# A change to a kernel

A Trainium2 kernel in raw Bass. Each change is traced through the code before it is run; then its result is given, and at the end why.

## The inputs

From the reference program:

~~~python
D_MODEL = 1024
BATCH = 1
SEQ = 512
DEPTH = 2
HEAD_DIM = 64
N_HEADS_A = D_MODEL // (2 * HEAD_DIM)
N_HEADS_B = D_MODEL // (2 * HEAD_DIM)
N_KV_B = N_HEADS_B // 4
N_HEADS_C = D_MODEL // HEAD_DIM
WINDOW_B = 128
DILATION_PAIRS = ((128, 1), (512, 4), (2048, 16))
BLOCK = 128
D_FF = 4 * D_MODEL
EPS = 1e-6
EVEN_IN_WIDTH = 3 * N_HEADS_A * HEAD_DIM + N_HEADS_B * HEAD_DIM + 2 * N_KV_B * HEAD_DIM
EVEN_MIX_WIDTH = (N_HEADS_A + N_HEADS_B) * HEAD_DIM
ODD_IN_WIDTH = 3 * N_HEADS_C * HEAD_DIM + N_HEADS_C
ODD_MIX_WIDTH = N_HEADS_C * HEAD_DIM
CHUNK = 64
MEM_LEN = 256
N_A_LAYERS = DEPTH // 2
N_B_LAYERS = DEPTH - N_A_LAYERS
MEM_HEADS = 4
MEM_HEAD_DIM = 64
MEM_W = MEM_HEADS * MEM_HEAD_DIM
MAIN_W = D_MODEL - MEM_W
CONV_W = MAIN_W
CONV_K = 3
DIFF_HEAD_DIM = 64
DIFF_HEADS = MAIN_W // (2 * DIFF_HEAD_DIM)
DIFF_QK = DIFF_HEADS * DIFF_HEAD_DIM
ROPE_DIM = DIFF_HEAD_DIM // 4
ROPE_THETA = 500000.0
D_FF_2 = 4 * D_MODEL
Q_BLOCK = 128
SUBLN_EPS = 1e-5
def setup_inputs(seed=0):
    out = dict(first_inputs(seed))
    for name, value in second_inputs(seed + 1).items():
        if name != "x":
            out[name + "_2"] = value
    return out
def setup_inputs(seed=0):
    import zlib
    import numpy as np
    out = dict(_drawn_inputs(seed))
    spreads = {}
    factors = {'g_mix': 4.006,
     'a_q_gain': 8.0,
     'a_k_gain': 8.0,
     'b_q_gain': 8.0,
     'b_k_gain': 8.0,
     'c_q_gain': 8.0,
     'c_k_gain': 8.0,
     'norm_mix_2': 4.42,
     'norm_mlp_2': 29.199,
     'b_q_norm_2': 200.0,
     'b_lam_2': 7.976,
     'b_subln_2': 200.0,
     'kv_norm_2': 200.0,
     'k_norm_2': 200.0,
     'mem_norm_2': 38.057,
     'mem_q_norm_2': 51.21,
     'mem_k_norm_2': 36.452,
     'b_sinks': 64.0}
    for name, (base, spread) in spreads.items():
        noise = np.random.default_rng([zlib.crc32(name.encode()), seed]).standard_normal(out[name].shape)
        drawn = base * np.exp(spread * noise) if base else spread * noise
        out[name] = __import__('jax').numpy.asarray(drawn.astype(out[name].dtype))
    for name, factor in factors.items():
        out[name] = (out[name] * factor).astype(out[name].dtype)
    return out
~~~

## The kernel

This version passes the check below. Parts that the changes do not touch are left out, as marked.

~~~python
import numpy as np
import concourse.bass as bass
from concourse import mybir
from contextlib import ExitStack
F32 = mybir.dt.float32
F32R = mybir.dt.float32r
BF16 = mybir.dt.bfloat16
ALU = mybir.AluOpType
ACT = mybir.ActivationFunctionType
AX = mybir.AxisListType
P = 128
D = 1024
SEQ = 512
MEM = 256
FF = 4096
KT = D // P
TB = SEQ // P
HD = 64
TILE = 512
EPS = 1e-6
SUBLN_EPS = 1e-5
BIG = 1e30
LAM_INIT = 0.8 - 0.6 * float(np.exp(-0.3 * 1))
RING = 8
PAIRS = 4
HALVES = 2
HID = FF // HALVES // P
C_IDENT, C_MEAN, C_DELTA, C_LOGW, C_WIN, C_TRI, C_CAUSAL, C_CHUNK, C_COS, C_SIN = (
    0, 128, 256, 768, 1280, 1536, 2048, 2176, 2304, 2336)
C_ALL = 2368
V_GAIN = {n: 8 * i for i, n in enumerate(
    ["mix0", "mix1", "mlp0", "mlp1", "mixb0", "mixb1", "mlpb0", "mlpb1", "kv", "mem"])}
V_CONV = 80
V_SUB = 98
V_HEAD = {n: 99 + HD * i for i, n in enumerate(
    ["aq", "ak", "bq", "bk", "cq", "ck", "dq", "dk", "mq0", "mq1", "mk0", "mk1"])}
V_SINK = 99 + 12 * HD
V_FORGET = V_SINK + 8
V_LAM = V_FORGET + 16
V_ALL = V_LAM + 256
DILATIONS = ((128, 1), (512, 4), (2048, 16))
# ... lines 42 to 51 left out
    near = p - np.arange(256)[None] + 128
# ... lines 53 to 60 left out
    for at, fn in ((C_COS, np.cos), (C_SIN, np.sin)):
        c[:, at:at + TB * half] = fn(ang).astype(np.float32).reshape(TB, P, half).transpose(1, 0, 2).reshape(P, -1)
    return c
class Group:
    def __init__(self, form, width=TILE, heads=0, gains=(), rope=0, qk=(), scale=1.0, v=None, t=None):
        self.form = form
        self.width = width
        self.slots = 8 if width == TILE else 4
        self.heads = heads
        self.gains = gains
        self.rope = rope
        self.qk = qk
        self.scale = scale
        self.v = v
        self.t = t
class Stage:
    def __init__(self, kind, **kw):
        self.kind = kind
        self.norm = kw.get("norm")
        self.groups = kw.get("groups", [])
        self.mem = kw.get("mem", False)
        self.rbc = kw.get("rbc", False)
        self.forget = kw.get("forget", False)
        self.heads = kw.get("heads", [])
        self.diff = kw.get("diff", False)
        self.z = kw.get("z", 0)
        self.last = kw.get("last", False)
class Head:
    def __init__(self, qs, ks, keys, v, tile=None, base=0, piece=None,
                 bias=None, slope=0.0, mask=None, sink=None, forget=None):
        self.qs, self.ks = qs, ks
        self.v = v
        self.tile, self.base = tile, base
        self.piece = piece
        self.bias, self.slope, self.mask, self.sink, self.forget = bias, slope, mask, sink, forget
        self.lo = [k[0] for k in keys]
        self.n = [P * (k[1] - k[0]) for k in keys]
        self.at_p = [sum(self.n[:i]) for i in range(TB)]
        last = max(k[1] for k in keys)
        self.queries = [[i for i, k in enumerate(keys) if k[0] <= j < k[1]] for j in range(last)]
        self.at_t = [P * sum(len(q) for q in self.queries[:j]) for j in range(last)]
MLP_TILES = 64
MLP_GROUPS = 6
TURN = dict(tile=MLP_TILES, group=MLP_GROUPS, free=24, stat=1, var=1, hid=HID, bc=1,
            rn=1)
def build(nc, w_all, w_f, x_t, mem_t, consts_d, vecs_d, out_t):
    ctx = ExitStack()
    with ctx:
        def sb(name, shape, dt=F32, where=ctx):
            return where.enter_context(nc.sbuf_tensor(name, shape, dt))
        def sem(name):
            return ctx.enter_context(nc.semaphore(name))
        xT = sb("xT", [P, KT, SEQ])
        stage_w = sb("stage_w", [P, PAIRS, 2, TILE])
        w_hi = sb("w_hi", [P, RING, TILE], F32R)
        w_lo = sb("w_lo", [P, RING, TILE], F32R)
        cst = sb("cst", [P, C_ALL])
        vec = sb("vec", [P, V_ALL])
        mem_kT = sb("mem_kT", [P, 2, 2, MEM])
        mem_v = sb("mem_v", [P, 2, 2, MEM])
        rms_bc = sb("rms_bc", [P, SEQ])
        ssum = sb("ssum", [P, SEQ])
        sqb = sb("sqb", [P, 2, SEQ])
        wf_in = sb("wf_in", [P, P])
        wf_hi = sb("wf_hi", [P, P], F32R)
        wf_lo = sb("wf_lo", [P, P], F32R)
        c_hi = sb("c_hi", [16, SEQ], F32R)
# ... lines 128 to 148 left out
        h_hi = sb("h_hi", [P, KT, SEQ], F32R)
        h_lo = sb("h_lo", [P, KT, SEQ], F32R)
        only = ExitStack()
        hid_hi = sb("hid_hi", [P, HID, SEQ], F32R, only)
        hid_lo = sb("hid_lo", [P, HID, SEQ], F32R, only)
        relu = sb("relu", [P, 2, SEQ], F32, only)
        hsq = sb("hsq", [P, 2, SEQ], F32, only)
        only.close()
        arena = sb("arena", [P, 18 * 1024])
        qT = arena[:, 0:4096].rearrange("p (j n) -> p j n", j=KT)
        kT = arena[:, 4096:8192].rearrange("p (j n) -> p j n", j=KT)
        vN = arena[:, 8192:12288].rearrange("p (b n) -> p b n", b=TB)
        vD = arena[:, 8192:11264].rearrange("p (b n) -> p b n", b=TB)
        uP = arena[:, 8192:8192 + 6 * 514].rearrange("p (j n) -> p j n", j=6)
# ... lines 163 to 168 left out
        ps = [ctx.enter_context(nc.psum_tensor(f"ps{i}", [P, 512], F32)) for i in range(8)]
# ... lines 170 to 173 left out
        s_whi = sem("s_whi")
        s_wlo = sem("s_wlo")
        s_used = sem("s_used")
        s_free = sem("s_free")
# ... lines 178 to 180 left out
        s_sqc = sem("s_sqc")
# ... lines 182 to 187 left out
        s_rbc = sem("s_rbc")
        s_t = sem("s_t")
        s_tr = sem("s_tr")
        s_tra = sem("s_tra")
        s_trv = sem("s_trv")
        s_score = sem("s_score")
        s_max = sem("s_max")
        s_prob = sem("s_prob")
        s_pn = sem("s_pn")
        s_pt = sem("s_pt")
        s_pta = sem("s_pta")
        s_ptv = sem("s_ptv")
        s_pv = sem("s_pv")
# ... lines 201 to 212 left out
        s_chi = sem("s_chi")
        s_clo = sem("s_clo")
        s_set = sem("s_set")
        s_seta = sem("s_seta")
        s_act = sem("s_act")
        s_dve = sem("s_dve")
        s_out = sem("s_out")
        def tiles(tensor, first, n):
            return [tensor[:, first + j, :] for j in range(n)]
        def v_to(first):
            return lambda b, w: vN[:, b, first:first + w]
        ATT = -(HD ** -0.5)
        stages = []
# ... lines 226 to 228 left out
        stages.append(Stage("proj", norm="mix0", groups=[
# ... lines 230 to 233 left out
            Group("N", v=v_to(0))]))
        def rows(tensor, tile, base):
            return tensor[base:base + HD, tile, :]
        causal = [(0, i + 1) for i in range(TB)]
        near = [(max(0, i - 1), i + 1) for i in range(TB)]
        slopes = [float(np.float32(2.0 ** (-8.0 * i / 16))) for i in range(1, 17)]
        def v_from(tensor, first, width=HD):
            return lambda j: tensor[:, j, first:first + width]
        heads = [Head([rows(qT, h // 2, HD * (h % 2))], [rows(kT, h // 2, HD * (h % 2))], causal,
                      v_from(vN, HD * h), h // 2, HD * (h % 2), bias="dilated", slope=slopes[8 + h])
                 for h in range(8)]
        heads += [Head([rows(qT, 4 + h % 4, HD * (h // 4))], [rows(kT, 4, HD * (h // 4))], near,
                       v_from(vN, 512 + HD * (h // 4)), 4 + h // 2, HD * (h % 2), bias="window",
                       slope=slopes[h], sink=h) for h in range(8)]
        stages.append(Stage("attn", heads=heads))
        stages.append(Stage("out"))
        stages.append(Stage("mlp", norm="mlp0"))
        stages.append(Stage("proj", norm="mix1", forget=True, groups=[
            Group("N", heads=8, gains=((0, 8, "cq"),), qk=tiles(qT, 0, 4), scale=ATT),
            Group("N", heads=8, gains=((0, 8, "cq"),), qk=tiles(qT, 4, 4), scale=ATT),
            Group("N", heads=8, gains=((0, 8, "ck"),), qk=tiles(kT, 0, 4)),
            Group("N", heads=8, gains=((0, 8, "ck"),), qk=tiles(kT, 4, 4)),
            Group("N", v=v_to(0)), Group("N", v=v_to(512))]))
        stages.append(Stage("attn", heads=[
            Head([rows(qT, h // 2, HD * (h % 2))], [rows(kT, h // 2, HD * (h % 2))], causal,
                 v_from(vN, HD * h), h // 2, HD * (h % 2), mask=causal_b, forget=h) for h in range(16)]))
        stages.append(Stage("out"))
        stages.append(Stage("mlp", norm="mlp1"))
        def memory_heads(layer):
            return [Head([rows(qT, 6 + h // 2, HD * (h % 2))],
                         [mem_kT[HD * (h % 2):HD * (h % 2) + HD, layer, h // 2, :]], [(0, 2)] * TB,
                         (lambda l, h: lambda j: mem_v[:, l, j, HD * h:HD * h + HD])(layer, h),
                         6 + h // 2, HD * (h % 2)) for h in range(4)]
        c_t = [("c", j) for j in range(6)] + [("h", j) for j in range(6)] + [("b", j) for j in range(6)]
        stages.append(Stage("proj", norm="mixb0", rbc=True, groups=[
            Group("T", t=c_t[0:4]),
            Group("N", width=256, heads=4, gains=((0, 4, "mq0"),), qk=tiles(qT, 6, 2), scale=ATT),
# ... lines 271 to 279 left out
            Group("N", heads=8, gains=((0, 8, "dk"),), rope=8, qk=tiles(kT, 0, 4)),
            Group("N", heads=4, gains=((0, 4, "dk"),), rope=4, qk=tiles(kT, 4, 2),
                  v=lambda b, w: vD[:, b, 0:w]),
            Group("N", v=lambda b, w: vD[:, b, 256:256 + w])]))
        stages.append(Stage("attn", diff=True, heads=[
            Head([rows(qT, 3 * n + h // 2, HD * (h % 2)) for n in range(2)],
                 [rows(kT, 3 * n + h // 2, HD * (h % 2)) for n in range(2)], causal,
                 v_from(vD, P * h, P), piece=h, mask=chunk_b) for h in range(6)] + memory_heads(1)))
        stages.append(Stage("out"))
        stages.append(Stage("mlp", norm="mlpb1", last=True))
        at = dict(tile=0, group=0, free=0, hin=0, sq=0, stat=0, var=0, bc=0, t=0, tra=0, trv=0, rn=0,
                  sm=0, unit=0, head=0, pt=0, pta=0, ptv=0, hid=0, tr=0)
        carry = None
        x_free = 0
        for n, s in enumerate(stages):
            s.prev, s.next = (stages[n - 1] if n else None), (stages[n + 1] if n + 1 < len(stages) else None)
            s.at = dict(at)
            s.carry = carry
# ... lines 298 to 325 left out
                        at["t"] += 1
                        at["tr"] += 1
                        at["tra"] += (len(g.qk) + 1) // 2
                        at["trv"] += len(g.qk) // 2
                assert not carry or stages[n + 1].kind == "proj"
            elif s.kind == "attn":
                for place, h in enumerate(s.heads):
                    h.sm0, h.unit0, h.idx, h.pt0 = at["sm"], at["unit"], at["head"], at["pt"]
                    h.copied = []
                    for j in range(len(h.queries)):
                        at["pt"] += 1
                        at["ptv" if j % 2 else "pta"] += 1
                        h.copied.append((s_ptv, at["ptv"]) if j % 2 else (s_pta, at["pta"]))
                    at["sm"] += TB * len(h.qs)
                    at["unit"] += TB
                    at["head"] += 1
                    if h.piece is None and h.base:
                        at["hin"] += 1
                        h.hin = at["hin"] + min(place + 2, s.z)
                at["hin"] += s.z
# ... lines 346 to 361 left out
        TOTAL = at["tile"]
        LOADED = TOTAL + 8
        assert LOADED == w_all.shape[0] * 2, (LOADED, w_all.shape)
        class Order:
            def __init__(self, eng, step):
                self.eng, self.step, self.n, self.last = eng, step, {}, None
            def do(self, ins, signal=None):
                self.last = signal or self.step
                ins.then_inc(self.last, 1)
                self.n[id(self.last)] = self.n.get(id(self.last), 0) + 1
            def sync(self):
                self.eng.wait_ge(self.last, self.n[id(self.last)])
        block = ctx.enter_context(nc.Block())
        @block.sync
        def _(sp):
            sp.dma_start(vec[:, 0:V_CONV], vecs_d[:, 0:V_CONV]).then_inc(s_in[1], 16)
            for q in range(PAIRS):
                sp.dma_start(stage_w[:, q], w_all[q]).then_inc(s_load[q], 16)
            sp.dma_start(vec[:, V_CONV:], vecs_d[:, V_CONV:]).then_inc(s_in[5], 16)
            sp.dma_start(wf_in[:], w_f).then_inc(s_in[4], 16)
            whole = LOADED // RING
            with sp.Fori(1, whole) as c:
                for q in range(PAIRS):
                    sp.wait_ge(s_wlo, c * RING + (2 * q + 2 - RING))
                    sp.dma_start(stage_w[:, q], w_all[c * PAIRS + q]).then_inc(s_load[q], 16)
            for q in range((LOADED - whole * RING) // 2):
                sp.wait_ge(s_wlo, (whole - 1) * RING + 2 * q + 2)
                sp.dma_start(stage_w[:, q], w_all[whole * PAIRS + q]).then_inc(s_load[q], 16)
            for n in range(KT):
                sp.wait_ge(s_free, at["free"] - 8 + n + 1)
                sp.dma_start(out_t[n * P:(n + 1) * P, :], xT[:, n, :]).then_inc(s_out, 16)
            sp.wait_ge(s_out, 16 * KT)
        @block.gpsimd
        def _(pool):
            def low(slot, ready):
                pool.wait_ge(s_whi, ready)
                nc.gpsimd.tensor_tensor(w_lo[:, slot], stage_w[:, slot // 2, slot % 2],
                                        w_hi[:, slot].bitcast(F32), ALU.subtract).then_inc(s_wlo, 1)
            whole = LOADED // RING
            with pool.Fori(0, whole) as c:
                for j in range(RING):
                    low(j, c * RING + (j + 1))
            for j in range(LOADED - whole * RING):
                low(j, whole * RING + j + 1)
        @block.tensor
        def _(pe):
            mm = nc.tensor.matmul
            passes = ((0, 0), (0, 1), (1, 0))
            def bank(group, b):
                return ps[4 * (group % 2) + b]
            def wait_weights(n, i=None, d=0):
                pe.wait_ge(s_wlo, n + 1 if i is None else i * d + (n + 1))
            def group_mm(s, g, k, slot, part, first, last):
                w = (w_hi, w_lo)
                h = (hid_hi, hid_lo) if s.mem else (h_hi, h_lo)
# ... lines 417 to 428 left out
            def stat_mm(s, to):
                ins = None
                for b in range(2 if s.mem else TB):
                    ins = mm(to[:, b:b + 1], ssum[:, b * P:(b + 1) * P], mean_w[:, 0:1], start=True, stop=True)
                ins.then_inc(s_stat, 1)
            def bc_mm(to):
                for b in range(TB):
                    ins = mm(to[:, b * P:(b + 1) * P], mean_w, rms_bc[:, b * P:(b + 1) * P],
                             start=True, stop=True)
                ins.then_inc(s_bc, 1)
            def transposes(g):
                pe.wait_ge(s_t, g.t0 + 1)
                pe.wait_ge(s_free, g.free0 + g.blocks)
                for c in range(len(g.qk)):
                    for b in range(g.blocks):
                        ins = nc.tensor.transpose(bank(g.grp, c)[:, b * P:(b + 1) * P],
                                                  tn[:, g.grp % 2, b, c * P:(c + 1) * P], ident)
                ins.then_inc(s_tr, 1)
            def proj(s):
                A = s.at
                other = s.groups[0].grp + 1
                for gi, g in enumerate(s.groups):
# ... lines 451 to 454 left out
                    if need:
                        pe.wait_ge(s_free, need)
                    if gi == 1:
                        pe.wait_ge(s_rn, A["rn"] + 1)
# ... lines 459 to 462 left out
                    if before and before.heads:
                        pe.wait_ge(s_tra, before.tra0 + (len(before.qk) + 1) // 2)
                        if len(before.qk) > 1:
                            pe.wait_ge(s_trv, before.trv0 + len(before.qk) // 2)
                    parts = TILE // g.width
                    for j in range(g.slots):
                        wait_weights(g.tile0 + j)
                        for part in range(parts):
# ... lines 471 to 473 left out
                            ins = group_mm(s, g, k, (g.tile0 + j) % RING, part, k == 0, k == KT - 1)
                        ins.then_inc(s_used, 1)
                        if gi == 0 and j == g.slots * 3 // 4 - 1:
                            pe.wait_ge(s_sqc, A["sq"] + 8)
                            if s.prev:
                                pe.wait_ge(s_free, g.free0)
                            stat_mm(s, bank(other, 0))
                        if gi and prev.heads and j == g.slots * 3 // 4 - 1:
                            transposes(prev)
                        if s.forget and gi == 5 and j == 5:
                            pe.wait_ge(s_flog, 1)
                            pe.wait_ge(s_free, g.free0)
                            for b in range(TB):
                                cm = mm(bank(g.grp + 1, 0)[0:16, b * P:SEQ], fl[:, b * 16:(b + 1) * 16],
# ... lines 488 to 505 left out
            def attention(s):
                A = s.at
                pe.wait_ge(s_free, A["free"])
                pe.wait_ge(s_tra, A["tra"])
                pe.wait_ge(s_trv, A["trv"])
                if s.heads[0].forget is not None:
                    pe.wait_ge(s_clo, 1)
                def scores(h, i, m):
                    sm = h.sm0 + i * len(h.qs) + m
                    n, first = h.n[i], h.lo[i] * P
                    out = ps[sm % 3]
                    if sm - 3 >= A["sm"]:
                        pe.wait_ge(s_prob, sm - 3 + 1)
                    plain = h.mask is None and h.forget is None
                    ins = mm(out[:, 0:n], h.qs[m][:, i * P:(i + 1) * P], h.ks[m][:, first:first + n],
                             start=True, stop=plain)
                    if h.forget is not None:
                        sel = ident_r[0:16, h.forget:h.forget + 1].to_broadcast([16, P])
                        for c in (c_hi, c_lo):
                            ins = mm(out[:, 0:n], sel, c[:, 0:n], start=False, stop=False)
                    if h.mask is not None:
                        ins = mm(out[:, n - P:n], ident_b[:], h.mask[:], start=False, stop=True)
                    ins.then_inc(s_score, 1)
                def turn(h, j):
                    if j == 0:
                        pe.wait_ge(s_pn, h.unit0 + TB)
                    if h.idx > A["head"]:
                        before = s.heads[h.idx - A["head"] - 1]
                        if j < len(before.queries):
                            pe.wait_ge(*before.copied[j])
                    for n, i in enumerate(h.queries[j]):
                        a = h.at_p[i] + (j - h.lo[i]) * P
                        ins = nc.tensor.transpose(ps[3 + j][:, n * P:(n + 1) * P], prob[:, h.idx % 2, a:a + P], ident)
                    ins.then_inc(s_pt, 1)
                def free_output(h):
                    if h.idx > A["head"]:
                        before = s.heads[h.idx - A["head"] - 1]
                        if before.piece is not None:
                            pe.wait_ge(s_o, before.piece + 1)
                        else:
                            pe.wait_ge(s_hlo, before.hin)
                def piece_values(h):
                    for j in range(TB):
                        pe.wait_ge(*h.copied[j])
                    free_output(h)
                    for i in range(TB):
                        for k in range(i + 1):
                            a = h.at_t[k] + (i - k) * P
                            ins = mm(ps[7][:, i * P:(i + 1) * P], probT[:, h.idx % 2, a:a + P], h.v(k),
                                     start=k == 0, stop=k == i)
                    ins.then_inc(s_pv, 1)
# ... lines 557 to 602 left out
            def out_proj(s):
                A = s.at
# ... lines 605 to 615 left out
                for gi in range(2):
                    for j in range(KT):
# ... lines 618 to 621 left out
                        for b in range(4):
                            for m, (a, c) in enumerate(passes):
                                ins = mm(bank(g0 + gi, b)[:, :], (w_hi, w_lo)[a][:, n % RING, b * P:(b + 1) * P],
                                         (h_hi, h_lo)[c][:, j, :], start=j == 0 and m == 0,
                                         stop=j == KT - 1 and m == 2)
                        ins.then_inc(s_used, 1)
            def mlp(s):
                A = s.at
                g0 = A["group"]
                with pe.Fori(0, HALVES) as i:
                    for gi in range(MLP_GROUPS):
                        up = gi < 4
                        base = 8 * gi if up else 32 + 16 * (gi - 4)
                        for j in range(8 if up else 16):
                            t = base + j
                            n = A["tile"] + t
                            pe.wait_ge(s_wlo, i * MLP_TILES + (n + 1))
                            if gi == 0:
                                pe.wait_ge(s_hlo, A["hin"] + j + 1)
# ... lines 641 to 664 left out
        def source(s):
            return (kT, MEM) if s.mem else (xT, SEQ)
        def hi_lo(s):
            return (hid_hi, hid_lo) if s.mem else (h_hi, h_lo)
        @block.scalar
        def _(act):
            order = Order(act, s_act)
            do, sync = order.do, order.sync
            act.dma_start(kT[:, :, 0:MEM], mem_t.rearrange("(k p) n -> p k n", p=P)).then_inc(s_in[2], 16)
            act.dma_start(xT[:], x_t.rearrange("(k p) n -> p k n", p=P)).then_inc(s_in[3], 16)
            act.dma_start(cst[:], consts_d).then_inc(s_in[0], 16)
            split = [0]
            def split_to(limit):
                while split[0] < min(limit, LOADED):
                    n = split[0]
                    act.wait_ge(s_load[n // 2 % PAIRS], 16 * (n // RING + 1))
                    if n >= RING:
                        act.wait_ge(s_used, n - RING + 1)
                    do(nc.scalar.activation(w_hi[:, n % RING], stage_w[:, n // 2 % PAIRS, n % 2], ACT.Copy), s_whi)
                    split[0] += 1
            def square(q, src, scale=1.0):
                if q >= 2:
                    act.wait_ge(s_sqc, q - 1)
                do(nc.scalar.activation(sqb[:, q % 2, 0:src.shape[-1]], src, ACT.Square, scale=scale), s_sq)
            def norm_input(s, tiles):
                A = s.at
# ... lines 691 to 693 left out
                if s.h_free:
                    act.wait_ge(s_used, s.h_free)
                for j in tiles:
                    if s.x_free:
                        act.wait_ge(s_free, s.x_free - KT + j + 1)
                    do(nc.scalar.activation(hi_lo(s)[0][:, j, 0:m], x[:, j, 0:m], ACT.Copy,
                                            scale=vec[:, g + j:g + j + 1]), s_hhi)
                    square(A["sq"] + j, x[:, j, 0:m])
            def take_root(v, w):
                act.wait_ge(s_var, v + 1)
                do(nc.scalar.activation(root[:, 0:w], var[:, 0:w], ACT.Sqrt), s_root)
            def head_squares(s, g):
                act.wait_ge(s_used, g.end)
                act.wait_ge(s_rn, s.at["rn"] + 1)
                for b in range(g.blocks):
                    square(g.sq0 + b, ps[4 * (g.grp % 2) + b][:, 0:HD * g.heads], rn[:, b:b + 1])
                take_root(g.var, g.heads * g.blocks)
            def transposed(g):
                for c in range(0, len(g.qk), 2):
                    act.wait_ge(s_tr, g.tr0 + 1)
                    do(nc.scalar.activation(g.qk[c], ps[4 * (g.grp % 2) + c][:, 0:P * g.blocks], ACT.Copy,
                                            scale=g.scale), s_tra)
            def proj(s):
                A = s.at
# ... lines 718 to 745 left out
            def attention(s):
                A = s.at
                split_to(A["tile"] + RING)
                def exps(h, i):
                    unit = h.unit0 + i
                    for m in range(len(h.qs)):
                        sm = h.sm0 + i * len(h.qs) + m
                        col = slice(sm % 16, sm % 16 + 1)
                        act.wait_ge(s_max, sm + 1)
                        if m == 1:
                            dst = sqb[:, unit % 2, 0:h.n[i]]
                            if unit - 2 >= A["unit"]:
                                act.wait_ge(s_pn, unit - 1)
                        else:
                            dst = prob[:, h.idx % 2, h.at_p[i]:h.at_p[i] + h.n[i]]
                            if h.idx - 2 >= A["head"]:
                                old = s.heads[h.idx - 2 - A["head"]]
                                act.wait_ge(s_pt, old.pt0 + len(old.queries))
                        if h.sink is not None:
                            do(nc.scalar.activation(esink[:, col], nsink[:, h.sink:h.sink + 1],
                                                    ACT.Exp, scale=-1.0, bias=mneg[:, col]))
                        src = dst if h.bias is not None else ps[sm % 3][:, 0:h.n[i]]
                        do(nc.scalar.activation(dst, src, ACT.Exp, scale=-1.0, bias=mneg[:, col],
                                                accum_out=den[:, col]), s_prob)
                def copies(h):
                    if h.idx - 2 >= A["head"]:
                        act.wait_ge(s_pv, h.idx - 1)
                    for j in range(0, len(h.queries), 2):
                        act.wait_ge(s_pt, h.pt0 + j + 1)
                        w = P * len(h.queries[j])
                        do(nc.scalar.activation(probT[:, h.idx % 2, h.at_t[j]:h.at_t[j] + w], ps[3 + j][:, 0:w],
                                                ACT.Copy), s_pta)
                def output(h):
                    if h.piece is not None:
                        act.wait_ge(s_pv, h.idx + 1)
                        p = pieces[h.piece // 2][:, :, (h.piece % 2) * P:(h.piece % 2) * P + P]
                        do(nc.scalar.activation(p, ps[7][:, :].rearrange("p (b d) -> p b d", b=TB), ACT.Copy), s_o)
                    elif h.base:
                        act.wait_ge(s_pv, h.idx + 1)
                        do(nc.scalar.activation(h_hi[:, h.tile, :], ps[7][:, :], ACT.Copy), s_hhi)
                for n in range(len(s.heads) + 2):
                    new = s.heads[n] if n < len(s.heads) else None
                    for i in range(3 if new else 0):
                        exps(new, i)
                    if n >= 2:
                        output(s.heads[n - 2])
                    if 0 <= n - 1 < len(s.heads):
                        copies(s.heads[n - 1])
                    if new:
                        exps(new, 3)
                    if s.diff and n == 8:
# ... lines 797 to 802 left out
                    if n < s.z:
                        act.wait_ge(s_used, A["tile"])
                        act.wait_ge(s_z, n + 1)
                        do(nc.scalar.activation(h_hi[:, n, :], qT[:, n, :], ACT.Copy), s_hhi)
            def out_proj(s):
                A = s.at
                split_to(A["tile"] + RING)
                if s.prev.diff:
                    for c in range(6):
                        act.wait_ge(s_tr, A["tr"] + c + 1)
                        do(nc.scalar.activation(h_hi[:, c, :], ps[4 * ((A["group"] + 1) % 2) + c % 4][:, :], ACT.Copy,
                                                scale=vec[:, V_SUB:V_SUB + 1]), s_hhi)
                split_to(A["tile"] + 16 + RING)
                norm_input(s.next, range(KT))
            def mlp(s):
                A = s.at
                for half in range(HALVES):
# ... lines 820 to 822 left out
                    for u in range(4):
                        split_to(t0 + 8 * (u + 1) + RING)
                        for b in range(4):
                            t = 4 * u + b
                            hid = A["hid"] + half * HID + t
                            act.wait_ge(s_free, A["free"] + 24 * half + t + 1)
                            if hid >= 2:
                                act.wait_ge(s_hid, hid - 1)
                            do(nc.scalar.activation(hsq[:, t % 2], relu[:, t % 2], ACT.Square), s_hsq)
                            sync()
# ... lines 833 to 850 left out
        def _(dve):
# ... lines 852 to 855 left out
            def norm_input(s, tiles):
                A = s.at
# ... lines 858 to 871 left out
            def rsqrt(out, v, w, signal=None):
                dve.wait_ge(s_root, v + 1)
                do(nc.vector.reciprocal(inv[:, 0:w], root[:, 0:w]))
                sync()
                do(tt(newt[:, 0:w], inv[:, 0:w], inv[:, 0:w], ALU.mult))
                sync()
                do(tt(newt[:, 0:w], newt[:, 0:w], var[:, 0:w], ALU.mult))
                sync()
                do(vs(newt[:, 0:w], newt[:, 0:w], -0.5, 1.5, ALU.mult, ALU.add))
                sync()
                do(tt(out, inv[:, 0:w], newt[:, 0:w], ALU.mult), signal)
                sync()
            def token_norm(s, other, turn=0):
                A = s.at
# ... lines 886 to 896 left out
            def forget_gates(s):
                bank = ps[4 * ((s.groups[0].grp + 1) % 2) + 2]
                dve.wait_ge(s_fmm, 1)
                for b in range(TB):
                    do(stt(fz[:, 16 * b:16 * b + 16], bank[:, 16 * b:16 * b + 16], rn[:, b:b + 1],
                           vec[:, V_FORGET:V_FORGET + 16], ALU.mult, ALU.add))
                sync()
                do(stt(fa[:], fz[:], -1.0, fz[:], ALU.mult, ALU.max), s_fabs)
                dve.wait_ge(s_fln, 1)
                do(stt(fa[:], fz[:], 0.0, fl[:], ALU.min, ALU.subtract))
                sync()
                do(nc.vector.tensor_copy(fl[:], fa[:]), s_flog)
# ... lines 909 to 957 left out
            def values(g, b):
                q = g.heads * HD
                do(vs(g.v(b, g.width - q), ps[4 * (g.grp % 2) + b][:, q:g.width], rn[:, b:b + 1], None, ALU.mult),
                   s_free)
# ... lines 962 to 983 left out
            def transposed(g):
                for c in range(1, len(g.qk), 2):
                    dve.wait_ge(s_tr, g.tr0 + 1)
                    do(vs(g.qk[c], ps[4 * (g.grp % 2) + c][:, 0:P * g.blocks], g.scale, None, ALU.mult), s_trv)
            def proj(s):
                A = s.at
# ... lines 990 to 1018 left out
            def attention(s):
                A = s.at
# ... lines 1021 to 1067 left out
                def copies(h):
                    if len(h.queries) > 1 and h.idx - 2 >= A["head"]:
                        dve.wait_ge(s_pv, h.idx - 1)
                    for j in range(1, len(h.queries), 2):
                        dve.wait_ge(s_pt, h.pt0 + j + 1)
                        w = P * len(h.queries[j])
                        do(nc.vector.tensor_copy(probT[:, h.idx % 2, h.at_t[j]:h.at_t[j] + w], ps[3 + j][:, 0:w]), s_ptv)
                hin = [A["hin"]]
                def low_part(tile, src):
                    hin[0] += 1
                    dve.wait_ge(s_hhi, hin[0])
                    do(tt(h_lo[:, tile, :], src, h_hi[:, tile, :].bitcast(F32), ALU.subtract), s_hlo)
# ... lines 1080 to 1117 left out
            def residual(s, group, first):
                for b in range(4):
                    x = xT[:, first + b, :]
                    do(tt(x, x, ps[4 * (group % 2) + b][:, :], ALU.add), s_free)
                    yield b
            def out_proj(s):
                A = s.at
# ... lines 1125 to 1136 left out
            def mlp(s):
                A = s.at
# ... lines 1139 to 1142 left out
                    def low(t):
                        dve.wait_ge(s_hidhi, hid + t + 1)
                        do(tt(hid_lo[:, t], hsq[:, t % 2], hid_hi[:, t].bitcast(F32), ALU.subtract), s_hid)
# ... lines 1146 to 1206 left out
    def mem_kv(l):
        return square_tiles(a["w_mem_kv_2"][l])
    def mlp(up, down):
        out = []
        for h in range(HALVES):
            w = FF // HALVES
            out += square_tiles(up[:, h * w:(h + 1) * w]) + square_tiles(down[h * w:(h + 1) * w])
        return out
# ... lines 1215 to 1232 left out
def kernel(**inputs):
# ... lines 1234 to 1237 left out
    def column(v):
        return v.reshape(-1, P).T
    def across(v):
        return np.broadcast_to(v.reshape(1, -1), (P, v.size))
# ... lines 1242 to 1259 left out
    args = [nc.dram_tensor(n, x.shape, _mybir.dt.from_np(x.dtype), kind="ExternalInput").ap()
            for n, x in arrays.items()]
    out = nc.dram_tensor("out_xT", (D, SEQ), _mybir.dt.float32, kind="ExternalOutput").ap()
# ... lines 1263 to 1267 left out
~~~

## The check

Each version is built for the chip and then run in the instruction-level simulator with its race detector on. The run must end, and the outputs must be finite and agree with the reference within bounds. A version can fail by a data race, a semaphore race, a deadlock, NaN or inf, wrong values, a read of memory that it has not written, or a refusal by the build. The simulator fills memory that was never written with NaN and refuses most reads of bytes that still belong to an earlier tile.

## Change 1, to the kernel above

~~~diff
--- before.py
+++ after.py
@@ -86,9 +86,11 @@
         self.z = kw.get("z", 0)
         self.last = kw.get("last", False)
 class Head:
-    def __init__(self, qs, ks, keys, v, tile=None, base=0, piece=None,
-                 bias=None, slope=0.0, mask=None, sink=None, forget=None):
+    def __init__(self, qs, ks, row, keys, v, tile=None, base=0, piece=None,
+                 shared=None, bias=None, slope=0.0, mask=None, sink=None, forget=None):
         self.qs, self.ks = qs, ks
+        self.shared = shared
+        self.row = row
         self.v = v
         self.tile, self.base = tile, base
         self.piece = piece
@@ -118,6 +120,9 @@
         vec = sb("vec", [P, V_ALL])
         mem_kT = sb("mem_kT", [P, 2, 2, MEM])
         mem_v = sb("mem_v", [P, 2, 2, MEM])
+        only = ExitStack()
+        norm_r = sb("norm_r", [P, 4, SEQ], F32R, only)
+        only.close()
         rms_bc = sb("rms_bc", [P, SEQ])
         ssum = sb("ssum", [P, SEQ])
         sqb = sb("sqb", [P, 2, SEQ])
@@ -153,6 +158,9 @@
         hid_lo = sb("hid_lo", [P, HID, SEQ], F32R, only)
         relu = sb("relu", [P, 2, SEQ], F32, only)
         hsq = sb("hsq", [P, 2, SEQ], F32, only)
+        only.close()
+        only = ExitStack()
+        arena_r = sb("arena_r", [P, 18, 1024], F32R, only)
         only.close()
         arena = sb("arena", [P, 18 * 1024])
         qT = arena[:, 0:4096].rearrange("p (j n) -> p j n", j=KT)
@@ -191,6 +199,8 @@
         s_tra = sem("s_tra")
         s_trv = sem("s_trv")
         s_score = sem("s_score")
+        s_qkhi = sem("s_qkhi")
+        s_qklo = sem("s_qklo")
         s_max = sem("s_max")
         s_prob = sem("s_prob")
         s_pn = sem("s_pn")
@@ -216,6 +226,7 @@
         s_seta = sem("s_seta")
         s_act = sem("s_act")
         s_dve = sem("s_dve")
+        s_pool = sem("s_pool")
         s_out = sem("s_out")
         def tiles(tensor, first, n):
             return [tensor[:, first + j, :] for j in range(n)]
@@ -239,12 +250,12 @@
         slopes = [float(np.float32(2.0 ** (-8.0 * i / 16))) for i in range(1, 17)]
         def v_from(tensor, first, width=HD):
             return lambda j: tensor[:, j, first:first + width]
-        heads = [Head([rows(qT, h // 2, HD * (h % 2))], [rows(kT, h // 2, HD * (h % 2))], causal,
+        heads = [Head([rows(qT, h // 2, HD * (h % 2))], [rows(kT, h // 2, HD * (h % 2))], HD * (h % 2), causal,
                       v_from(vN, HD * h), h // 2, HD * (h % 2), bias="dilated", slope=slopes[8 + h])
                  for h in range(8)]
-        heads += [Head([rows(qT, 4 + h % 4, HD * (h // 4))], [rows(kT, 4, HD * (h // 4))], near,
+        heads += [Head([rows(qT, 4 + h % 4, HD * (h // 4))], [rows(kT, 4, HD * (h // 4))], HD * (h // 4), near,
                        v_from(vN, 512 + HD * (h // 4)), 4 + h // 2, HD * (h % 2), bias="window",
-                       slope=slopes[h], sink=h) for h in range(8)]
+                       slope=slopes[h], sink=h, shared=h // 4) for h in range(8)]
         stages.append(Stage("attn", heads=heads))
         stages.append(Stage("out"))
         stages.append(Stage("mlp", norm="mlp0"))
@@ -255,13 +266,13 @@
             Group("N", heads=8, gains=((0, 8, "ck"),), qk=tiles(kT, 4, 4)),
             Group("N", v=v_to(0)), Group("N", v=v_to(512))]))
         stages.append(Stage("attn", heads=[
-            Head([rows(qT, h // 2, HD * (h % 2))], [rows(kT, h // 2, HD * (h % 2))], causal,
+            Head([rows(qT, h // 2, HD * (h % 2))], [rows(kT, h // 2, HD * (h % 2))], HD * (h % 2), causal,
                  v_from(vN, HD * h), h // 2, HD * (h % 2), mask=causal_b, forget=h) for h in range(16)]))
         stages.append(Stage("out"))
         stages.append(Stage("mlp", norm="mlp1"))
         def memory_heads(layer):
             return [Head([rows(qT, 6 + h // 2, HD * (h % 2))],
-                         [mem_kT[HD * (h % 2):HD * (h % 2) + HD, layer, h // 2, :]], [(0, 2)] * TB,
+                         [mem_kT[HD * (h % 2):HD * (h % 2) + HD, layer, h // 2, :]], HD * (h % 2), [(0, 2)] * TB,
                          (lambda l, h: lambda j: mem_v[:, l, j, HD * h:HD * h + HD])(layer, h),
                          6 + h // 2, HD * (h % 2)) for h in range(4)]
         c_t = [("c", j) for j in range(6)] + [("h", j) for j in range(6)] + [("b", j) for j in range(6)]
@@ -283,12 +294,19 @@
             Group("N", v=lambda b, w: vD[:, b, 256:256 + w])]))
         stages.append(Stage("attn", diff=True, heads=[
             Head([rows(qT, 3 * n + h // 2, HD * (h % 2)) for n in range(2)],
-                 [rows(kT, 3 * n + h // 2, HD * (h % 2)) for n in range(2)], causal,
+                 [rows(kT, 3 * n + h // 2, HD * (h % 2)) for n in range(2)], HD * (h % 2), causal,
                  v_from(vD, P * h, P), piece=h, mask=chunk_b) for h in range(6)] + memory_heads(1)))
         stages.append(Stage("out"))
         stages.append(Stage("mlp", norm="mlpb1", last=True))
+        tiles_r = arena_r[:].rearrange("p a (b n) -> p (a b) n", b=2)
+        for s in stages:
+            if s.kind == "attn":
+                two = 13 if s.heads[0].bias else 34
+                free = ([t[:, j, :] for j in range(6) for t in (h_hi, h_lo)] if s.diff else
+                        [norm_r[:, j, :] for j in range(4)] + [tiles_r[:, two + j, :] for j in range(2)])
+                s.slots = [free[n:n + 3] for n in range(0, len(free), 3)]
         at = dict(tile=0, group=0, free=0, hin=0, sq=0, stat=0, var=0, bc=0, t=0, tra=0, trv=0, rn=0,
-                  sm=0, unit=0, head=0, pt=0, pta=0, ptv=0, hid=0, tr=0)
+                  sm=0, unit=0, head=0, split=0, pt=0, pta=0, ptv=0, hid=0, tr=0)
         carry = None
         x_free = 0
         for n, s in enumerate(stages):
@@ -329,6 +347,7 @@
                         at["trv"] += len(g.qk) // 2
                 assert not carry or stages[n + 1].kind == "proj"
             elif s.kind == "attn":
+                units = []
                 for place, h in enumerate(s.heads):
                     h.sm0, h.unit0, h.idx, h.pt0 = at["sm"], at["unit"], at["head"], at["pt"]
                     h.copied = []
@@ -336,6 +355,15 @@
                         at["pt"] += 1
                         at["ptv" if j % 2 else "pta"] += 1
                         h.copied.append((s_ptv, at["ptv"]) if j % 2 else (s_pta, at["pta"]))
+                    h.splits = []
+                    for m in range(len(h.qs)):
+                        u = len(units)
+                        old = units[u - len(s.slots)] if u >= len(s.slots) else None
+                        at["split"] += 1
+                        h.splits.append(dict(slot=s.slots[u % len(s.slots)], ready=at["split"],
+                                             used=old[0] if old else None,
+                                             same=bool(old) and h.shared is not None and old[1] == h.shared))
+                        units.append((h.sm0 + (TB - 1) * len(h.qs) + m + 1, h.shared))
                     at["sm"] += TB * len(h.qs)
                     at["unit"] += TB
                     at["head"] += 1
@@ -397,12 +425,45 @@
                 pool.wait_ge(s_whi, ready)
                 nc.gpsimd.tensor_tensor(w_lo[:, slot], stage_w[:, slot // 2, slot % 2],
                                         w_hi[:, slot].bitcast(F32), ALU.subtract).then_inc(s_wlo, 1)
-            whole = LOADED // RING
-            with pool.Fori(0, whole) as c:
-                for j in range(RING):
-                    low(j, c * RING + (j + 1))
-            for j in range(LOADED - whole * RING):
-                low(j, whole * RING + j + 1)
+            def lows(n, limit):
+                while n < limit and n % RING:
+                    low(n % RING, n + 1)
+                    n += 1
+                rounds = (limit - n) // RING
+                if rounds > 1:
+                    with pool.Fori(0, rounds) as c:
+                        for j in range(RING):
+                            low(j, c * RING + (n + j + 1))
+                    n += rounds * RING
+                for m in range(n, limit):
+                    low(m % RING, m + 1)
+            def split_lo(h, m):
+                d = h.splits[m]
+                q2, k2, klo = d["slot"]
+                own, other = slice(h.row, h.row + HD), slice(HD - h.row, 2 * HD - h.row)
+                nk = h.ks[m].shape[-1]
+                pool.wait_ge(s_qkhi, d["ready"])
+                do(nc.gpsimd.tensor_tensor(q2[other, :], h.qs[m], q2[own, :].bitcast(F32), ALU.subtract),
+                   s_qklo if d["same"] else None)
+                sync()
+                if not d["same"]:
+                    do(nc.gpsimd.tensor_copy(k2[other, 0:nk], k2[own, 0:nk].bitcast(F32)))
+                    sync()
+                    do(nc.gpsimd.tensor_tensor(klo[own, 0:nk], h.ks[m], k2[own, 0:nk].bitcast(F32), ALU.subtract),
+                       s_qklo)
+                    sync()
+            order = Order(pool, s_pool)
+            do, sync = order.do, order.sync
+            done = 0
+            for s in stages:
+                if s.kind == "attn":
+                    lows(done, s.at["tile"] + RING)
+                    done = s.at["tile"] + RING
+                    pool.wait_ge(s_wlo, done)
+                    for h in s.heads:
+                        for m in range(len(h.qs)):
+                            split_lo(h, m)
+            lows(done, LOADED)
         @block.tensor
         def _(pe):
             mm = nc.tensor.matmul
@@ -517,8 +578,13 @@
                     if sm - 3 >= A["sm"]:
                         pe.wait_ge(s_prob, sm - 3 + 1)
                     plain = h.mask is None and h.forget is None
-                    ins = mm(out[:, 0:n], h.qs[m][:, i * P:(i + 1) * P], h.ks[m][:, first:first + n],
-                             start=True, stop=plain)
+                    d = h.splits[m]
+                    q2, k2, klo = d["slot"]
+                    own = slice(h.row, h.row + HD)
+                    pe.wait_ge(s_qklo, d["ready"])
+                    mm(out[:, 0:n], q2[:, i * P:(i + 1) * P], k2[:, first:first + n], start=True, stop=False)
+                    ins = mm(out[:, 0:n], q2[own, i * P:(i + 1) * P], klo[own, first:first + n],
+                             start=False, stop=plain)
                     if h.forget is not None:
                         sel = ident_r[0:16, h.forget:h.forget + 1].to_broadcast([16, P])
                         for c in (c_hi, c_lo):
@@ -783,10 +849,27 @@
                     elif h.base:
                         act.wait_ge(s_pv, h.idx + 1)
                         do(nc.scalar.activation(h_hi[:, h.tile, :], ps[7][:, :], ACT.Copy), s_hhi)
+                def split_hi(h):
+                    for m, d in enumerate(h.splits):
+                        q2, k2, _ = d["slot"]
+                        own = slice(h.row, h.row + HD)
+                        if d["used"]:
+                            act.wait_ge(s_score, d["used"])
+                        do(nc.scalar.activation(q2[own, :], h.qs[m], ACT.Copy), s_act if not d["same"] else s_qkhi)
+                        if not d["same"]:
+                            do(nc.scalar.activation(k2[own, 0:h.ks[m].shape[-1]], h.ks[m], ACT.Copy), s_qkhi)
+                act.wait_ge(s_free, A["free"])
+                act.wait_ge(s_used, A["tile"])
+                act.wait_ge(s_trv, A["trv"])
+                act.wait_ge(s_sqc, A["sq"])
+                sync()
+                split_hi(s.heads[0])
                 for n in range(len(s.heads) + 2):
                     new = s.heads[n] if n < len(s.heads) else None
                     for i in range(3 if new else 0):
                         exps(new, i)
+                        if i == 0 and n + 1 < len(s.heads):
+                            split_hi(s.heads[n + 1])
                     if n >= 2:
                         output(s.heads[n - 2])
                     if 0 <= n - 1 < len(s.heads):
~~~

### Trace

1. Hunks in order.
   - `Head` gains `row` (third positional) and `shared`.
   - `norm_r` [P,4,512] F32R is opened and closed before `rms_bc`, `ssum`, `sqb`. `arena_r` [P,18,1024] F32R is opened and closed before `arena`.
   - New semaphores: `s_qkhi`, `s_qklo`, `s_pool`.
   - All `Head(...)` calls pass the row. The window heads pass `shared=h // 4`.
   - `tiles_r` and `s.slots` are built, giving each slot (q2, k2, klo).
   - `at["split"]` and `h.splits` record slot, ready, used and same.
   - GpSimd: one weight loop becomes `lows` segments with `split_lo` between them.
   - PE `scores`: one fp32 matmul becomes two F32R matmuls, behind a wait on `s_qklo`.
   - ScalarE: `split_hi`, plus five waits at the start of attention.

2. Sizes of the aliases. `norm_r` is 4*512*4 = 8192 bytes per partition. `rms_bc` 2048 + `ssum` 2048 + `sqb` 4096 = 8192, so tiles 0, 1, 2, 3 lie on `rms_bc`, `ssum`, `sqb[0]`, `sqb[1]`. `arena_r` is 73728 bytes, equal to `arena`. `hid_hi` + `hid_lo` + `relu` + `hsq` = 32768*2 + 4096*2 = 73728 as well. No space is added. In the rearrangement, a steps 1024 and b steps 512, so (a b) is one dimension of 36 tiles.

3. Are the arena tiles free? With bias, `two` = 13: floats 6656 to 7679, which are kT tiles 5 and 6. The heads there read kT tiles 0 to 3 and 4 only. The memory input that once filled kT is read by an earlier stage, and PE's use of its split is before `s_used` reaches `A["tile"]`. For forget and memory heads `two` = 34: floats 17408 to 18431. vN ends at 12288. The names above it are in the left-out lines 163 to 168, so what lies in the last 1024 floats cannot be confirmed. Two prob and two probT buffers of 1280 floats each would end exactly at 17408, if they start at 12288.

4. Slots. Non-diff: six tiles give two slots, (rms_bc, ssum, sqb0) and (sqb1, two, two+1). Diff: twelve tiles give four slots over h_hi/h_lo 0..5. Does a diff stage still need those? Memory heads write `h_hi[:, h.tile]` with tiles 6 and 7. Tiles 0..5 are written in `out_proj`, by ScalarE after all its exps, hence after all scores. Diff exps with m == 1 use `sqb`, which the diff slots avoid. Non-diff stages have one q each, so they never take the `sqb` branch. The z stage writes h_hi 0..5, but it is non-diff and its slots are elsewhere. Closed.

5. Who else touches norm_r bytes when attention begins? `sqb` is read by VectorE for the sums, counted by `s_sqc`; `act.wait_ge(s_sqc, A["sq"])` closes it. `ssum` and `rms_bc` are read by `stat_mm` and `bc_mm` on PE, whose stage ends with `s_used`; `act.wait_ge(s_used, A["tile"])` follows. Projection evacuations count in `s_free`, also awaited. Whether VectorE's attention (lines 1021 to 1067, 1080 to 1117) uses these as scratch is not printed. The next `norm_input` in `out_proj` waits for residual `s_free`, which follows PE's projections and so all scores.

6. Semaphore counts. Each unit raises `at["split"]` by one. `split_hi` increments `s_qkhi` once: on q2 when same, otherwise on k2 with q2 on `s_act`. `split_lo` increments `s_qklo` once in either branch. Unit 0: ready 1. Unit 10 of the first attention: ready 11. The last unit of that stage: 16. Only one engine increments each. Could `s_qkhi` be seen before the q2 copy, which carries `s_act`, has finished? The Trainium skill states that ScalarE's queue is strict FIFO, and the k2 copy comes later on it. The printed esink activation followed by the Exp with `s_prob` has the same shape. Closed.

7. Slot reuse. `used` = sm0 + 3*len(qs) + m + 1. Unit 2 in the first stage reuses unit 0: sm0 = 0 gives 4, the score count after i = 3. ScalarE waits for it before writing q2 and k2. GpSimd writes only after `s_qkhi`, so it inherits that order. Diff head n+1 uses units 2n+2 and 2n+3, replacing units of head n-1.

8. `same`. Units 8 and 9: old units 6 and 7 have shared None, so False. Units 10, 11: old 8, 9 with shared 0, True. Units 12, 13: old 10, 11 with shared 0 against 1, False. Units 14, 15: True. k2 and klo of both slots hold the right key head, and row = 64*(h//4) agrees within a shared group. Closed.

9. GpSimd operands. `own` is 0:64 or 64:128 and `other` is the opposite half. Both subtract inputs start on the same partition; the output of the `q2` subtract starts 64 away. No PSUM is touched. The skill warns that a Pool instruction reading partitions another core wrote in the preceding one needs a semaphore wait. Each of the three instructions is followed by `sync()`, and `Order.n` counts per semaphore. `pool.wait_ge(s_wlo, done)` drains the weight work first. The skill does not forbid an output start different from the input's.

10. Arithmetic. The K = 128 product gives q_hi·k_hi + q_lo·k_hi, since k2's other half is a copy of k_hi. The K = 64 product adds q_hi·k_lo. Only lo·lo is missing, as in the three weight `passes`. start is on the first; stop is on the second only when plain, else on the mask matmul or, with forget, likewise. Both halves of q2 and k2 are written before `s_qklo`. Memory keys: nk = 256 and reads reach 256. `s_score` is on the last matmul. Closed.

11. `lows`. The while loop aligns n to 8. With rounds > 1 the loop waits c*8 + n + j + 1, first trip n+1..n+8, then n advances. A single round or remainder runs unrolled with m+1. All tiles to LOADED are covered once.

12. Does the GpSimd interleave deadlock? Before attention it needs `s_whi` to reach T+8; ScalarE's `split_to(A["tile"] + RING)` runs first in its attention. Tile T+7 needs `s_used` T and the load freed by `s_wlo` T, both reachable. PE uses no weights in attention. After it, `lows` resumes.

13. Does ScalarE's early split block? At n, after `exps(new, 0)`, it waits at most for head n-1's last score, which PE issued before head n's first. Head n+1's split thus waits on nothing ahead of it, and PE's `s_qklo` wait is met while ScalarE does exps 1 to 3. At n = 0, head 1 has no old unit. The initial `split_hi(heads[0])` sits behind waits that earlier stages meet.

14. Inputs of the splits. qT and kT tiles come from ScalarE (`s_tra`, own, `sync()`) and VectorE (`s_trv`, awaited). GpSimd reads them after `s_qkhi`, so it is ordered too. The z stage's qT tiles 0..5 do not meet its heads' tiles 6 and 7.

15. Weighing. No printed line shows a fault. The riskiest new access is the ScalarE/GpSimd write over `rms_bc`, `ssum` and `sqb`; the waits on `s_free`, `s_used` and `s_sqc` close it. What remains open is hidden scratch use in VectorE's attention and arena floats from 17408. The forecast is a pass.

Verdict before the run: it passes the check (chance of passing: 79 in 100).

### Result

The version passed the check.

## Why change 1 passed

A near version failed with a data race:

~~~text
RaceCondition: Serialization hazard (Pool instruction with Q7 core 4 writing SBUF partitions 64-79 then Pool instruction with Q7 core 0 writing SBUF partitions 64-79): the earlier instruction is Pool instruction #71 and engine Pool is only synchronized with Pool instructions through #63 when the current instruction issues; two Q7 cores both reading, or both writing, the same 16 SBUF partitions at the same time can corrupt data and hang the Pool engine (seen on trn2 hardware). Make the Pool engine wait for the earlier instruction's completion before it issues the current one.
Earlier instruction:
[cut]
~~~

From that version to this one:

~~~diff
--- before.py
+++ after.py
@@ -444,10 +444,15 @@
                 nk = h.ks[m].shape[-1]
                 pool.wait_ge(s_qkhi, d["ready"])
-                last = nc.gpsimd.tensor_tensor(q2[other, :], h.qs[m], q2[own, :].bitcast(F32), ALU.subtract)
+                do(nc.gpsimd.tensor_tensor(q2[other, :], h.qs[m], q2[own, :].bitcast(F32), ALU.subtract),
+                   s_qklo if d["same"] else None)
+                sync()
                 if not d["same"]:
-                    last.then_inc(s_pool, 1)
-                    nc.gpsimd.tensor_copy(k2[other, 0:nk], k2[own, 0:nk].bitcast(F32)).then_inc(s_pool, 1)
-                    last = nc.gpsimd.tensor_tensor(klo[own, 0:nk], h.ks[m], k2[own, 0:nk].bitcast(F32), ALU.subtract)
-                last.then_inc(s_qklo, 1)
+                    do(nc.gpsimd.tensor_copy(k2[other, 0:nk], k2[own, 0:nk].bitcast(F32)))
+                    sync()
+                    do(nc.gpsimd.tensor_tensor(klo[own, 0:nk], h.ks[m], k2[own, 0:nk].bitcast(F32), ALU.subtract),
+                       s_qklo)
+                    sync()
+            order = Order(pool, s_pool)
+            do, sync = order.do, order.sync
             done = 0
             for s in stages:
@@ -455,4 +460,5 @@
                     lows(done, s.at["tile"] + RING)
                     done = s.at["tile"] + RING
+                    pool.wait_ge(s_wlo, done)
                     for h in s.heads:
                         for m in range(len(h.qs)):
~~~

The easiest place to break is the hand-over on GpSimd between weight work and splits. `low` covers all 128 partitions from start 0, so core 4 writes partitions 64-79 of `w_lo`. For a head with `row` 0, `q2[other, :]` starts at partition 64, and there core 0 writes 64-79. Different buffers do not help, because the hazard goes by partitions.

The deciding rule comes from the message: two Q7 cores must not both read, or both write, the same 16 partitions at once. The skill page supplies the missing order: consecutive Pool instructions are no barrier between cores.

The near version's message names core 4 in #71, then core 0. A split instruction spans 64 partitions, so it uses only cores 0 to 3, and #71 must be a `low`. The gap from #63 to #71 is 8, the size of `RING`. `pool.wait_ge(s_wlo, done)` closes that pair.

The reverse hand-over, a split followed by a `low`, is closed by the last `sync()` of each branch in `split_lo`. Between two splits core 0 always has 64-79 or 0-15 according to the start, so the same partitions keep the same core. Whether the inner `sync()` calls are needed is not run. The kernel before the change had only full-width `low` instructions, with one core per partition group throughout.

On a chip. No chip run of this version is shown, and a pass in the simulator leaves that open.

The trace in hindsight. The forecast was right. Step 9 decided it: it cites both `sync()` and the drain through `pool.wait_ge(s_wlo, done)`. Its reason was a read of another core's output, whereas the near version broke on two cores writing the same partitions; steps 9 and 15 never name that pair, and step 15 ranks another access as riskiest.

Step 3 rests on a guess that prob and probT start at 12288, step 5 on left-out VectorE lines, and step 6 on FIFO order plus a similar printed case. The run settles, for the simulator only, the open doubts about hidden scratch and the last 1024 floats of the arena.

To carry over. When GpSimd instructions starting at partition 64 are mixed with full-width ones, map each operand's partitions to Q7 cores from its start, and check for a completion wait at every hand-over in both directions, even where the buffers differ.
